# A change to a kernel

A Trainium2 kernel in Tile for eight cores. Each change is traced through the code before it is run; then its result is given, and at the end why.

## The inputs

From the reference program:

~~~python
D_MODEL = 1024
BATCH = 1
SEQ = 1024
DEPTH = 1
CHUNK = 64
N_META = 16
DN_HEADS = 8
DN_DK = 128
DN_DV = 256
DN_CONV = 4
DN_QK = DN_HEADS * DN_DK
DN_V = DN_HEADS * DN_DV
SB_HEADS = 8
SB_DH = 128
SB_W = SB_HEADS * SB_DH
SB_BLOCK = 128
D_FF = -(-8 * D_MODEL // (3 * 256)) * 256
PROJ_WIDTH = 2 * DN_QK + 2 * DN_V + 2 * DN_HEADS + 3 * SB_W + 2 * D_MODEL
RMS_EPS = 1e-6
L2_EPS = 1e-6
kernel_name = 'hybrid_gdn_stickbreak_block'
_drawn_inputs = setup_float32
def setup_float32(seed: int = 0) -> dict:
    key = jax.random.key(0)
    ks = jax.random.split(key, 20)
    f32 = jnp.float32
    def nrm(k, shape, fan_in):
        return jax.random.normal(k, shape, f32) * (fan_in ** -0.5)
    def gain(k, n):
        return 1.0 + 0.02 * jax.random.normal(k, (DEPTH, n), f32)
    dt = jnp.exp(jax.random.uniform(ks[7], (DEPTH, DN_HEADS), f32) * (math.log(0.1) - math.log(1e-3)) + math.log(1e-3))
    return {
        'x': jax.random.normal(ks[0], (BATCH, SEQ, D_MODEL), f32),
        'meta_tokens': jax.random.normal(ks[1], (N_META, D_MODEL), f32),
        'norm_mix_gain': gain(ks[2], D_MODEL),
        'w_in': nrm(ks[3], (DEPTH, D_MODEL, PROJ_WIDTH), D_MODEL),
        'conv_q': nrm(ks[4], (DEPTH, DN_CONV, DN_QK), DN_CONV),
        'conv_k': nrm(ks[5], (DEPTH, DN_CONV, DN_QK), DN_CONV),
        'conv_v': nrm(ks[6], (DEPTH, DN_CONV, DN_V), DN_CONV),
        'dn_a_log': jnp.log(jax.random.uniform(ks[8], (DEPTH, DN_HEADS), f32, 1.0, 16.0)),
        'dn_dt_bias': dt + jnp.log(-jnp.expm1(-dt)),
        'dn_out_norm_gain': gain(ks[9], DN_DV),
        'sb_q_norm_gain': gain(ks[10], SB_DH),
        'sb_k_norm_gain': gain(ks[11], SB_DH),
        'w_branch_dn': nrm(ks[12], (DEPTH, DN_V, D_MODEL), DN_V),
        'w_branch_sb': nrm(ks[13], (DEPTH, SB_W, D_MODEL), SB_W),
        'w_out': nrm(ks[14], (DEPTH, D_MODEL, D_MODEL), D_MODEL),
        'norm_ffn_gain': gain(ks[15], D_MODEL),
        'w_ffn_in': nrm(ks[16], (DEPTH, D_MODEL, 2 * D_FF), D_MODEL),
        'w_ffn_out': nrm(ks[17], (DEPTH, D_FF, D_MODEL), D_FF),
    }
def setup_float32(seed=0):
    import zlib
    import numpy as np
    out = dict(_drawn_inputs(seed))
    spreads = {}
    factors = {'norm_mix_gain': 3.92,
     'dn_out_norm_gain': 8.0,
     'sb_q_norm_gain': 24.999,
     'sb_k_norm_gain': 25.452,
     'norm_ffn_gain': 12.824}
    for name, (base, spread) in spreads.items():
        noise = np.random.default_rng([zlib.crc32(name.encode()), seed]).standard_normal(out[name].shape)
        drawn = base * np.exp(spread * noise) if base else spread * noise
        out[name] = __import__('jax').numpy.asarray(drawn.astype(out[name].dtype))
    for name, factor in factors.items():
        out[name] = (out[name] * factor).astype(out[name].dtype)
    return out
def setup_inputs():
    return {k: jnp.asarray(v).astype(jnp.bfloat16) for k, v in setup_float32(0).items()}
~~~

## The kernel

This version passes the check below. Lines that stand in the diff are not repeated here, as marked.

~~~python
from contextlib import ExitStack
import numpy as np
import ml_dtypes
import concourse.bass as bass
from concourse.bass import opposite_side
import concourse.tile as tile
from concourse import mybir
from concourse.kernels.custom_comms.mesh import tile_mesh_alltoall_device, tile_mesh_allgather_device
BF = mybir.dt.bfloat16
F32 = mybir.dt.float32
AF = mybir.ActivationFunctionType
OP = mybir.AluOpType
GROUPS = [list(range(8))]
EIGHT = ("core_a", "core_b", "hbm")
P = 128
NC = 9
T = NC * P
PAD = 112
EPS = 1e-6
NEG = -1e30
O_DQ, O_DK, O_DV, O_DZ, O_AB, O_SQ, O_SK, O_SV, O_GD, O_GS = 0, 1024, 2048, 4096, 6144, 6160, 7184, 8208, 9232, 10256
W_Q, W_K, W_V, W_SQ, W_Z, W_SK, W_SV, W_A, W_B, W_N = 0, 128, 256, 512, 640, 896, 1024, 1152, 1153, 1154
D_FF = 2816
def input_shard_spec():
    return {
        "conv_q": (None, None, EIGHT),
        "conv_k": (None, None, EIGHT),
        "conv_v": (None, None, EIGHT),
        "dn_a_log": (None, EIGHT),
        "dn_dt_bias": (None, EIGHT),
    }
def _tables():
    r = np.arange(P)
    j, i = r[:, None], r[None, :]
    t = [
        (j == i).astype(np.float32),
        (j <= i).astype(np.float32),
        np.where(j < i, 0.0, NEG),
        np.where(j <= i, 0.0, NEG),
        np.where(i < j, 0.0, NEG),
    ]
    for lv in range(7):
        b = 1 << lv
        same = (j // (2 * b)) == (i // (2 * b))
        t.append(-1.0 * (same & ((j // b) % 2 == 0) & ((i // b) % 2 == 1)))
    return np.concatenate(t, axis=1).astype(ml_dtypes.bfloat16)
R_MIX, R_FFN, R_DNG, R_SBQ, R_SBK, R_CQ, R_CK, R_CV, R_N = 0, 8, 16, 18, 19, 20, 24, 28, 36
def flat(ap):
    return ap.rearrange("p a b -> p (a b)")
def kernel(tc, ins, outs):
    nc = tc.nc
    out = outs[0]
    pid_s = nc.sync.partition_id()
    pid_p = nc.gpsimd.partition_id()
    table = nc.inline_tensor(_tables())
    NT = 12
    right = opposite_side(nc.default_side)
# ... lines 58 to 65 stand in the diff
    ):
        def DN():
            return dnp.tile([P, 512], F32, name="psd", tag="dn")
        def FL():
            return flp.tile([P, 512], F32, name="psf", tag="fl")
        def TP():
            return tpp.tile([P, 8, P], BF, name="pst", tag="tp")
        send_d = exch.tile([P, 8, 256], BF, name="send_d")
        recv_d = exch.tile([P, 8, 256], BF, name="recv_d")
        send_s = exch.tile([P, 8, P], BF, name="send_s")
        recv_s = exch.tile([P, 8, P], BF, name="recv_s")
        sgt = exch.tile([P, 16, P], BF, name="sgt")
        tab = cst.tile([P, NT, P], BF, name="tab")
        id32 = cst.tile([P, P], F32, name="id32")
        tri32 = cst.tile([P, P], F32, name="tri32")
        ones32 = cst.tile([P, P], F32, name="ones32")
        onesb = cst.tile([P, P], BF, name="onesb")
        rowsb = cst.tile([P, P], BF, name="rowsb")
        gf = cst.tile([P, R_N], F32, name="gf")
        dec = cst.tile([P, 2], BF, name="dec")
        decf = cst.tile([P, 2], F32, name="decf")
        negA = cst.tile([P, 1], F32, name="negA")
        sgain = cst.tile([P, 1], F32, name="sgain")
# ... lines 89 to 94 stand in the diff
        pG = stG.enter_context(tc.sbuf_pool(name="pG", bufs=1, side=right))
        stA = ExitStack()
        pA = stA.enter_context(tc.sbuf_pool(name="pA", bufs=1, side=right))
        def gunit(name):
            return pG.tile([P, 8, 1024], BF, name=name, tag="wG", bufs=2)
        win = ins["w_in"][0].rearrange("(k p) c -> p k c", p=P)
        xr = ins["x"][0].rearrange("(n p) d -> p n d", p=P)
        hnT = pA.tile([P, 8, T], BF, name="hnT")
        Wh = pA.tile([P, 8, W_N], BF, name="Wh")
        wab = pA.tile([P, 8, 16], BF, name="wab")
        xm = pA.tile([P, 1024], BF, name="xm")
        xall = gunit("xall")
# ... lines 107 to 120 stand in the diff
            eng = nc.scalar if r0 == R_MIX else nc.gpsimd
            eng.dma_start(out=rowsb[r0:r0 + n, :], in_=ins[name][0].rearrange("(k p) -> k p", p=P))
        nc.scalar.dma_start(out=rowsb[R_CQ:R_CQ + 4, :], in_=ins["conv_q"][0])
        nc.scalar.dma_start(out=rowsb[R_CK:R_CK + 4, :], in_=ins["conv_k"][0])
        for v in range(2):
            nc.scalar.dma_start(out=rowsb[R_CV + 4 * v:R_CV + 4 * v + 4, :], in_=ins["conv_v"][0][:, v * P:(v + 1) * P])
        nc.gpsimd.dma_start(out=dec[:, 0:1], in_=ins["dn_a_log"][:, :].to_broadcast([P, 1]))
        nc.gpsimd.dma_start(out=dec[:, 1:2], in_=ins["dn_dt_bias"][:, :].to_broadcast([P, 1]))
        def wload(dst, off, w):
            nc.sync.dma_start(out=Wh[:, :, dst:dst + w], in_=win[:, :, bass.ds(pid_s * w + off, w)])
        wload(W_K, O_DK, P)
        wload(W_Q, O_DQ, P)
        nc.sync.dma_start(out=wab[:], in_=win[:, :, O_AB:O_AB + 16])
        wload(W_V, O_DV, 256)
        wgd = gunit("wgd")
        nc.sync.dma_start(out=wgd[:], in_=win[:, :, O_GD:O_GD + 1024])
        wload(W_SQ, O_SQ, P)
        wload(W_SK, O_SK, P)
        wload(W_Z, O_DZ, 256)
        wload(W_SV, O_SV, P)
        wgs = gunit("wgs")
        nc.sync.dma_start(out=wgs[:], in_=win[:, :, O_GS:O_GS + 1024])
        nc.vector.memset(ones32[:], 1.0)
        nc.vector.memset(onesb[:], 1.0)
        nc.vector.tensor_copy(id32[:], tab[:, 0, :])
        nc.vector.tensor_copy(tri32[:], tab[:, 1, :])
        pr = TP()
        nc.tensor.transpose(pr[:, 0, :], rowsb[:], ident)
# ... lines 149 to 158 stand in the diff
        rstd = p1.tile([P, NC], F32, name="rstd")
        gmix = gf[:, R_MIX:R_MIX + 8].unsqueeze(2).to_broadcast([P, 8, P])
        for n in (1, 2, 0, 3, 4, 5, 6, 7, 8):
            xt = xm[:] if n == 0 else xall[:, n - 1, :]
            junk = pA.tile([P, 1024], BF, name="junk", tag="junk", bufs=2)
# ... lines 164 to 175 stand in the diff
            for k in range(8):
                nc.tensor.matmul(ps[:, 0:hi - lo], lhsT=Wh[:, k, woff:woff + P], rhs=hnT[:, k, lo:hi], start=(k == 0), stop=(k == 7))
        pre = pE.tile([P, 4, T], BF, name="pre")
        nc.gpsimd.memset(pre[:, :, 0:PAD], 0.0)
        kq = p1.tile([P, NC, 2, P], BF, name="kq")
        vT = p1.tile([P, 2, T], BF, name="vT", tag="t4608")
        nc.gpsimd.memset(kq[:, 0, :, :], 0.0)
        nc.gpsimd.memset(vT[:, :, 0:PAD], 0.0)
# ... lines 184 to 194 stand in the diff
            for k in range(8):
                nc.tensor.matmul(psab[:, 2 * c:2 * c + 2], lhsT=hnT[:, k, c * P:(c + 1) * P], rhs=Wh[:, k, W_A:W_A + 2], start=(k == 0), stop=(k == 7), skip_group_check=True)
        nc.vector.tensor_copy(ab[:], psab[:, 0:2 * NC].rearrange("p (c t) -> p t c", t=2))
        sqkq = pE.tile([P, NC, 2, P], BF, name="sqkq")
        for pi, (lo, hi) in enumerate(PIECES):
            for a in (1, 0):
                if a == 0 and pi == 0:
                    continue
                ps = DN()
                conv(ps, a, lo, hi)
                s = 1 - a
                if pi == 0:
                    silu = nc.scalar.activation(kq[:, 0, s, PAD:], ps[:, 0:hi - lo], AF.Silu)
                else:
                    c0 = lo // P
                    silu = nc.scalar.activation(kq[:, c0:c0 + 4, s, :], ps[:].rearrange("p (c t) -> p c t", t=P), AF.Silu)
            c0, c1 = (0, 1) if pi == 0 else (lo // P, lo // P + 4)
            nc.vector.tensor_tensor(sqkq[:, c0:c1, :, :], kq[:, c0:c1, :, :], kq[:, c0:c1, :, :], OP.mult)
        pss = DN()
        for c in range(NC):
            for s in range(2):
                nc.tensor.matmul(pss[:, 16 * s + c:16 * s + c + 1], lhsT=sqkq[:, c, s, :], rhs=onesb[:, 0:1], start=True, stop=True, skip_group_check=True)
        lnr = p1.tile([P, 2, NC], F32, name="lnr")
        sp = p1.tile([P, 2, NC], F32, name="sp")
        spa = p1.tile([P, 2, NC], F32, name="spa")
        nc.vector.tensor_scalar(ab[:, 0, :], ab[:, 0, :], decf[:, 1:2], None, OP.add)
        nc.vector.tensor_scalar_mul(ab[:, 1, :], ab[:, 1, :], -1.0)
        nc.vector.scalar_tensor_tensor(spa[:], ab[:], -1.0, ab[:], OP.mult, OP.min)
        with tc.issue_after(silu.ins):
            pre_t = nc.scalar.preload_act_table_set("natural_log_exp_and_others")
        with tc.issue_after(pre_t.ins):
            nc.scalar.activation(negA[:], decf[:, 0:1], AF.Exp)
            nc.scalar.activation(spa[:], spa[:], AF.Exp)
            nc.scalar.activation(spa[:], spa[:], AF.Ln, bias=1.0)
            nc.vector.tensor_scalar_add(lnr[:], pss[:, 0:32].rearrange("p (s c) -> p s c", s=2)[:, :, 0:NC], EPS)
            nc.scalar.activation(lnr[:], lnr[:], AF.Ln)
        nc.vector.tensor_scalar_mul(negA[:], negA[:], -1.0)
        nc.vector.scalar_tensor_tensor(sp[:], ab[:], 0.0, spa[:], OP.max, OP.add)
        g = p1.tile([P, NC], F32, name="g")
        nc.vector.tensor_scalar(g[:], sp[:, 0, :], negA[:, 0:1], None, OP.mult)
        psg = DN()
        nc.tensor.matmul(psg[:, 0:NC], lhsT=tri32[:], rhs=g[:], start=True, stop=True, skip_group_check=True)
        nc.tensor.matmul(psg[:, 16:16 + NC], lhsT=ones32[:], rhs=g[:], start=True, stop=True, skip_group_check=True)
        cols = p1.tile([P, 6, NC], F32, name="cols")
        ecol = p1.tile([P, 6, NC], F32, name="ecol")
        gc = p1.tile([P, NC], F32, name="gc")
        nc.vector.tensor_copy(gc[:], psg[:, 0:NC])
        nc.vector.tensor_copy(cols[:, 2, :], psg[:, 16:16 + NC])
        nc.vector.tensor_scalar_mul(cols[:, 4, :], sp[:, 1, :], -1.0)
        nc.vector.tensor_scalar_mul(lnr[:], lnr[:], -0.5)
        nc.vector.tensor_sub(cols[:, 5, :], lnr[:, 0, :], gc[:])
        nc.vector.tensor_add(cols[:, 0, :], gc[:], lnr[:, 0, :])
        nc.vector.tensor_add(cols[:, 0, :], cols[:, 0, :], cols[:, 4, :])
        nc.vector.scalar_tensor_tensor(cols[:, 1, :], gc[:], -0.5 * float(np.log(128.0)), lnr[:, 1, :], OP.add, OP.add)
        nc.vector.tensor_add(cols[:, 3, :], cols[:, 5, :], cols[:, 2, :])
        LA = p1.tile([P, NC, 2, P], BF, name="LA")
        for c in range(NC):
            psb = DN()
            nc.tensor.matmul(psb[:, 0:256], lhsT=ident, rhs=flat(tab[:, 2:4, :]), start=True, stop=False, skip_group_check=True)
            for s in range(2):
                nc.tensor.matmul(psb[:, s * P:(s + 1) * P], lhsT=cols[:, s, c:c + 1].to_broadcast([P, P]), rhs=id32[:], start=False, stop=(s == 1), skip_group_check=True)
            D = pA.tile([P, 256], F32, name="D", tag="D", bufs=2)
            d_last = nc.scalar.activation(D[:], psb[:, 0:256], AF.Exp, bias=cols[:, 5, c:c + 1])
            psk = DN()
            nc.tensor.matmul(psk[:, 0:256], lhsT=kq[:, c, 0, :], rhs=flat(kq[:, c, :, :]), start=True, stop=True)
            nc.vector.tensor_mul(flat(LA[:, c, :, :]), psk[:, 0:256], D[:])
        with tc.issue_after(d_last.ins):
            d_last = nc.scalar.activation(ecol[:, 0:5, :], cols[:, 0:5, :], AF.Exp)
        nc.vector.tensor_scalar_mul(ecol[:, 0, :], ecol[:, 0, :], -1.0)
        G3 = ((0, 3), (3, 6), (6, 9))
        Xt = p1.tile([P, NC, P], BF, name="Xt", tag="t2304")
        X = [Xt[:, c0:c1, :] for (c0, c1) in G3]
        Y = [p1.tile([P, 3, P], BF, name=f"Y{i}") for i in range(3)]
        def um(gi, lv):
            c0 = G3[gi][0]
            t = pA.tile([P, 3, P], BF, name="UM", tag=f"UM{gi}")
            if gi == 2:
                for q in range(3):
                    nc.gpsimd.tensor_mul(t[:, q, :], LA[:, c0 + q, 0, :], tab[:, 5 + lv, :])
            else:
                nc.vector.tensor_tensor(t[:], LA[:, c0:c0 + 3, 0, :], tab[:, 5 + lv:6 + lv, :].to_broadcast([P, 3, P]), OP.mult)
            return t
        def mm3(lhs, rhs):
            ps = DN()
            for q in range(3):
                nc.tensor.matmul(ps[:, q * P:(q + 1) * P], lhsT=lhs[:, q, :], rhs=rhs if rhs is ident else rhs[:, q, :], start=True, stop=True, skip_group_check=True)
            return ps
        i3 = tab[:, 0:1, :].to_broadcast([P, 3, P])
        for gi in range(3):
            u0 = um(gi, 0)
            ps = mm3(u0, ident)
            nc.vector.tensor_tensor(X[gi], ps[:, 0:384].rearrange("p (a b) -> p a b", b=P), i3, OP.add)
            nc.vector.tensor_tensor(Y[gi][:], u0[:], i3, OP.add)
        for lv in range(1, 7):
            for gi in range(3):
                ul = um(gi, lv)
                ps = mm3(ul, X[gi])
                Pm = pA.tile([P, 3, P], BF, name="Pm", tag=f"Pm{gi}")
                nc.scalar.copy(flat(Pm[:]), ps[:, 0:384])
                psy = mm3(Pm, Y[gi])
                if lv < 6:
                    psx = mm3(Y[gi], Pm)
                nc.vector.tensor_add(flat(Y[gi][:]), psy[:, 0:384], flat(Y[gi][:]))
# ... lines 298 to 303 stand in the diff
                proj(ps, woff, lo, hi)
                nc.scalar.copy(pre[:, a, lo:hi], ps[:, 0:hi - lo])
        with tc.issue_after(d_last.ins):
            for pi, (lo, hi) in enumerate(PIECES):
                for a in (2, 3):
                    ps = FL()
                    conv(ps, a, lo, hi)
# ... lines 311 to 316 stand in the diff
        vk = pL.tile([P, NC, 384], BF, name="vk")
        kd = pL.tile([P, NC, P], BF, name="kd")
        uw = pL.tile([P, NC, 384], BF, name="uw")
        wT = pL.tile([P, NC, P], BF, name="wT")
        GT = pL.tile([P, NC, P], BF, name="GT")
        S32 = pL.tile([P, 256], F32, name="S32")
        Sb = pL.tile([P, NC, 256], BF, name="Sb")
        oall = pL.tile([P, 8, 256], F32, name="oall")
        oss = p1.tile([P, 8], F32, name="oss")
        ors = p1.tile([P, 8], F32, name="ors")
        for c in range(NC):
            pt = TP()
            nc.tensor.transpose(pt[:, 0, :], kq[:, c, 0, :], ident)
            nc.tensor.transpose(pt[:, 1, :], vT[:, 0, c * P:(c + 1) * P], ident)
            nc.tensor.transpose(pt[:, 2, :], vT[:, 1, c * P:(c + 1) * P], ident)
            nc.vector.tensor_scalar(vk[:, c, 256:384], pt[:, 0, :], ecol[:, 0, c:c + 1], None, OP.mult)
            nc.vector.tensor_scalar(kd[:, c, :], pt[:, 0, :], ecol[:, 3, c:c + 1], None, OP.mult)
            nc.vector.tensor_scalar(vk[:, c, 0:256], flat(pt[:, 1:3, :]), ecol[:, 4, c:c + 1], None, OP.mult)
        for c in range(NC):
            if c < NC - 1:
                ps = DN()
                nc.tensor.matmul(ps[:, 0:384], lhsT=Yf[c], rhs=vk[:, c, :], start=True, stop=True)
                nc.scalar.copy(uw[:, c, :], ps[:, 0:384])
            if c > 0:
                ps = DN()
                nc.tensor.matmul(ps[:, 0:P], lhsT=vk[:, c, 256:384], rhs=Yf[c], start=True, stop=True, skip_group_check=True)
                if c < NC - 1:
                    nc.tensor.matmul(ps[:, P:2 * P], lhsT=uw[:, c, 256:384], rhs=kd[:, c, :], start=True, stop=True, skip_group_check=True)
                    nc.vector.tensor_copy(GT[:, c, :], ps[:, P:2 * P])
                nc.scalar.copy(wT[:, c, :], ps[:, 0:P])
        for c in range(NC - 1):
            ps = DN()
            nc.tensor.matmul(ps[:, 0:256], lhsT=kd[:, c, :], rhs=uw[:, c, 0:256], start=True, stop=(c == 0))
            if c == 0:
                nc.vector.tensor_copy(Sb[:, 1, :], ps[:, 0:256])
                nc.vector.tensor_copy(S32[:], ps[:, 0:256])
            else:
                nc.tensor.matmul(ps[:, 0:256], lhsT=GT[:, c, :], rhs=Sb[:, c, :], start=False, stop=True)
                nc.vector.scalar_tensor_tensor(Sb[:, c + 1, :], S32[:], ecol[:, 2, c:c + 1], ps[:, 0:256], OP.mult, OP.add)
                if c < NC - 2:
                    nc.vector.scalar_tensor_tensor(S32[:], S32[:], ecol[:, 2, c:c + 1], ps[:, 0:256], OP.mult, OP.add)
        for c in range(1, NC):
            ps = DN()
            nc.tensor.matmul(ps[:, 0:256], lhsT=Yf[c], rhs=vk[:, c, 0:256], start=True, stop=False, skip_group_check=True)
            nc.tensor.matmul(ps[:, 0:256], lhsT=wT[:, c, :], rhs=Sb[:, c, :], start=False, stop=True, skip_group_check=True)
            nc.tensor.matmul(ps[:, 256:512], lhsT=kq[:, c, 1, :], rhs=Sb[:, c, :], start=True, stop=True, skip_group_check=True)
            vn = rot.tile([P, 256], BF, name="vn", tag="vn")
            nc.vector.tensor_copy(vn[:], ps[:, 0:256])
            o1 = rot.tile([P, 256], F32, name="o1", tag="o1")
            nc.scalar.activation(o1[:], ps[:, 256:512], AF.Copy, scale=ecol[:, 1, c:c + 1])
            ps2 = DN()
            nc.tensor.matmul(ps2[:, 0:256], lhsT=LA[:, c, 1, :], rhs=vn[:], start=True, stop=True)
            nc.vector.tensor_add(oall[:, c - 1, :], ps2[:, 0:256], o1[:])
# ... lines 370 to 464 stand in the diff
        with tc.issue_after(d_last.ins):
            for i in range(8):
                nb = i + 2
# ... lines 468 to 474 stand in the diff
                    lo, hi = max(lob * P, PAD), hib * P
                    psz = FL()
                    nc.tensor.matmul(psz[:, 0:hi - lo], lhsT=qs[:, (i + 1) * P:(i + 2) * P], rhs=ks[:, lo:hi], start=True, stop=True)
                    if hib == nb:
                        nc.tensor.matmul(psz[:, hi - lo - P:hi - lo], lhsT=ident, rhs=tab[:, 4, :], start=False, stop=True, skip_group_check=True)
                    nc.scalar.activation(keep[:, lo:hi], psz[:, 0:hi - lo], AF.Sigmoid, scale=rq[:, i + 1:i + 2])
                    hib = lob
                hi = nb * P
                nc.gpsimd.memset(keep[:, hi:hi + 1], 1.0)
                rev = keep[:, PAD:hi][:, ::-1]
# ... lines 485 to 502 stand in the diff
            tc.sbuf_pool(name="rot2", bufs=1, reuse_waits="tile") as rot2,
        ):
            xown = p2.tile([P, 1024], BF, name="xown")
            nc.sync.dma_start(out=xown[:], in_=ins["x"][0, bass.ds(pid_s * P, P), :])
            wfi += [wfi_unit(p2.tile([P, 8, 1024], BF, name=f"wfi{u}"), u) for u in range(2, 4)]
            wfi += [wfi_unit(W2.tile([P, 8, 1024], BF, name=f"wfi{u}", tag=("wbd1", "wbs")[u - 4]), u) for u in range(4, 6)]
            wfo = []
            for u in range(3):
                n = min(8, 22 - 8 * u)
                t = p2.tile([P, 8, 1024], BF, name=f"wfo{u}") if u < 2 else W2.tile([P, 8, 1024], BF, name="wfo2", tag="wo")
                wfo.append(unit(t, [((n, 0, 1024), wfo_src[:, 8 * u:8 * u + n, :])]))
            mT = p2.tile([P, 8, P], BF, name="mT")
            t1 = [None, None]
            for m4 in range(2):
                psd = DN()
                for m in range(4):
                    mc = m4 * 4 + m
                    for kk in range(16):
                        nc.tensor.matmul(psd[:, m * P:(m + 1) * P], lhsT=wbd[kk // 8][:, kk % 8, mc * P:(mc + 1) * P],
                                         rhs=recv_d[:, kk // 2, (kk % 2) * P:(kk % 2 + 1) * P], start=(kk == 0), stop=(kk == 15))
                t1[m4] = rot2.tile([P, 512], F32, name="t1", tag="t1", bufs=2)
                nc.vector.tensor_mul(t1[m4][:], psd[:], flat(sgt[:, m4 * 4:m4 * 4 + 4, :]))
            for m4 in range(2):
                pse = DN()
                for m in range(4):
                    mc = m4 * 4 + m
                    for kk in range(8):
                        nc.tensor.matmul(pse[:, m * P:(m + 1) * P], lhsT=wbs[:, kk, mc * P:(mc + 1) * P],
                                         rhs=recv_s[:, kk, :], start=(kk == 0), stop=(kk == 7))
                t2 = rot2.tile([P, 512], F32, name="t2", tag="sg")
                nc.vector.tensor_mul(t2[:], pse[:], flat(sgt[:, 8 + m4 * 4:12 + m4 * 4, :]))
                nc.vector.tensor_add(flat(mT[:, m4 * 4:m4 * 4 + 4, :]), t1[m4][:], t2[:])
            hres = p2.tile([P, 1024], F32, name="hres")
            hn2 = p2.tile([P, 1024], BF, name="hn2")
            hss = p2.tile([P, 2], F32, name="hss")
            hr = p2.tile([P, 1], F32, name="hr")
            for n2 in range(2):
                psh = DN()
                for k in range(8):
                    nc.tensor.matmul(psh[:], lhsT=mT[:, k, :], rhs=wo[:, k, n2 * 512:(n2 + 1) * 512], start=(k == 0), stop=(k == 7))
                nc.vector.tensor_add(hres[:, n2 * 512:(n2 + 1) * 512], psh[:], xown[:, n2 * 512:(n2 + 1) * 512])
                nc.scalar.activation(hn2[:, n2 * 512:(n2 + 1) * 512], hres[:, n2 * 512:(n2 + 1) * 512], AF.Square, scale=1.0 / 32.0, accum_out=hss[:, n2:n2 + 1])
            nc.vector.tensor_add(hr[:], hss[:, 0:1], hss[:, 1:2])
            rsq(hr[:], hr[:])
            nc.vector.tensor_scalar(hn2[:], hres[:], hr[:, 0:1], None, OP.mult)
            pt = TP()
            for k in range(8):
                nc.tensor.transpose(pt[:, k, :], hn2[:, k * P:(k + 1) * P], ident)
            h2T = p2.tile([P, 8, P], BF, name="h2T")
            nc.vector.tensor_tensor(h2T[:], pt[:], gf[:, R_FFN:R_FFN + 8].unsqueeze(2).to_broadcast([P, 8, P]), OP.mult)
            act = p2.tile([P, 22, P], BF, name="act")
            for u, (f0, fw) in enumerate(FCH):
                nf = fw // P
                psa = DN()
                psu = DN()
                for f in range(nf):
                    for k in range(8):
                        nc.tensor.matmul(psa[:, f * P:(f + 1) * P], lhsT=wfi[u][:, k, f * P:(f + 1) * P], rhs=h2T[:, k, :], start=(k == 0), stop=(k == 7))
                for f in range(nf):
                    for k in range(8):
                        nc.tensor.matmul(psu[:, f * P:(f + 1) * P], lhsT=wfi[u][:, k, 512 + f * P:512 + (f + 1) * P], rhs=h2T[:, k, :], start=(k == 0), stop=(k == 7))
# ... lines 564 to 570 stand in the diff
                for kf in range(22):
                    nc.tensor.matmul(acc[:], lhsT=act[:, kf, :], rhs=wfo[kf // 8][:, kf % 8, n2 * 512:(n2 + 1) * 512], start=(kf == 0), stop=(kf == 21))
                nc.vector.tensor_add(res[:, n2, :], acc[:], hres[:, n2 * 512:(n2 + 1) * 512])
                tile_mesh_allgather_device(tc, every[:, n2, :, :], res[:, n2, :], "R p f -> S p R f", replica_groups=GROUPS)
                nc.sync.dma_start(out=out[0].rearrange("(r p) (n f) -> p n r f", p=P, f=512)[:, n2, :, :], in_=every[:, n2, :, :])
        st2.close()
        stG.close()
~~~

## The check

Each version is built for the chip and then run in the instruction-level simulator with its race detector on. The run must end, and the outputs must be finite and agree with the reference within bounds. A version can fail by a data race, a semaphore race, a deadlock, NaN or inf, wrong values, a read of memory that it has not written, or a refusal by the build. The simulator fills memory that was never written with NaN and refuses most reads of bytes that still belong to an earlier tile. Tile gives a tile its slot at its first write; tiles of one tag take their slots in the order in which the code first writes them, while other ready work may be reordered; a deadlock over slots is found when the kernel is built. The race detector takes semaphore waits and drains, with what follows from them, as order. Queue order serves between TensorE's matmuls and transposes, except in the row-tile case below; on another engine it does not order a compute instruction's write after an earlier compute instruction's read, whatever the distance. It also counts as data races, when nothing orders them, two engines on one PSUM bank and 32-partition quadrant, reads included; two matmuls from different row tiles of one tiling mode into one bank and quadrant; and two Pool instructions in which different Q7 cores both read or both write the same 16 partitions, the cores being counted from each operand's start partition. A wait on an engine's compute instruction covers its earlier compute instructions. Most reads of SBUF or PSUM bytes last written under another tensor's name are refused, padding included.

## Change 1, to the kernel above

~~~diff
--- before.py
+++ after.py
@@ -58,8 +58,8 @@
     with (
         tc.sbuf_pool(name="const", bufs=1) as cst,
         tc.sbuf_pool(name="exch", bufs=1) as exch,
-        tc.psum_pool(name="dn", bufs=4) as dnp,
-        tc.psum_pool(name="fl", bufs=2) as flp,
+        tc.psum_pool(name="dn", bufs=3) as dnp,
+        tc.psum_pool(name="fl", bufs=3) as flp,
         tc.psum_pool(name="tp", bufs=2) as tpp,
         nc.allow_non_contiguous_dma(reason="small columns"),
         nc.allow_low_precision(reason="bf16 compute"),
@@ -89,6 +89,7 @@
         ident = tab[:, 0, :]
         st = ExitStack()
         p1 = st.enter_context(tc.sbuf_pool(name="p1", bufs=1))
+        pS = st.enter_context(tc.sbuf_pool(name="pS", bufs=1))
         stE = ExitStack()
         pE = stE.enter_context(tc.sbuf_pool(name="pE", bufs=1))
         stG = ExitStack()
@@ -107,14 +108,15 @@
         mhalf = cst.tile([P, 8], F32, name="mhalf")
         nc.vector.memset(mhalf[:], -0.5)
         def rsq(dst, src):
-            nc.vector.tensor_scalar_add(dst, src, EPS)
+            nc.gpsimd.tensor_scalar_add(dst, src, EPS)
             nc.gpsimd.tensor_tensor(dst, dst, mhalf[:, 0:dst.shape[-1]], OP.pow)
+        nc.scalar.preload_act_table(AF.Silu)
+        nc.vector.memset(rowsb[:], 0.0)
         nc.vector.memset(xm[:], 0.0)
-        nc.vector.memset(rowsb[:], 0.0)
         nc.scalar.dma_start(out=flat(tab[:]), in_=table[:, :])
-        for h in range(4):
-            nc.sync.dma_start(out=xall[:, 2 * h:2 * h + 2, :], in_=xr[:, 2 * h:2 * h + 2, :])
-            if h == 0:
+        for h0, h1 in ((0, 1), (1, 2), (2, 4), (4, 6), (6, 8)):
+            nc.sync.dma_start(out=xall[:, h0:h1, :], in_=xr[:, h0:h1, :])
+            if h0 == 1:
                 nc.sync.dma_start(out=xm[PAD:, :], in_=ins["meta_tokens"][:, :])
         for r0, n, name in ((R_MIX, 8, "norm_mix_gain"), (R_DNG, 2, "dn_out_norm_gain"), (R_SBQ, 1, "sb_q_norm_gain"),
                             (R_SBK, 1, "sb_k_norm_gain"), (R_FFN, 8, "norm_ffn_gain")):
@@ -149,10 +151,6 @@
         nc.vector.tensor_copy(gf[:], pr[:, 0, 0:R_N])
         nc.vector.tensor_copy(decf[:], dec[:])
         nc.vector.tensor_mul(sgain[:], gf[:, R_SBQ:R_SBQ + 1], gf[:, R_SBK:R_SBK + 1])
-        diagw = pE.tile([P, 4, 4, P], BF, name="diagw")
-        for a, r0 in ((1, R_CK), (0, R_CQ), (2, R_CV), (3, R_CV + 4)):
-            for b in range(4):
-                nc.vector.tensor_scalar(diagw[:, a, b, :], ident, gf[:, r0 + b:r0 + b + 1], None, OP.mult)
         nc.gpsimd.tensor_copy(Wh[:, :, W_A:W_A + 1], wab[:, :, bass.ds(pid_p, 1)])
         nc.gpsimd.tensor_copy(Wh[:, :, W_B:W_B + 1], wab[:, :, bass.ds(pid_p + 8, 1)])
         ssq = p1.tile([P, NC], F32, name="ssq")
@@ -164,12 +162,15 @@
             nc.scalar.activation(junk[:], xt, AF.Square, scale=1.0 / 32.0, accum_out=ssq[:, n:n + 1])
             rsq(rstd[:, n:n + 1], ssq[:, n:n + 1])
             xs = pA.tile([P, 1024], BF, name="xs", tag="xs", bufs=2)
-            nc.vector.tensor_scalar(xs[:], xt, rstd[:, n:n + 1], None, OP.mult)
+            if n in (4, 6, 8):
+                nc.scalar.activation(xs[:], xt, AF.Copy, scale=rstd[:, n:n + 1])
+            else:
+                nc.vector.tensor_scalar(xs[:], xt, rstd[:, n:n + 1], None, OP.mult)
             pt = TP()
             for k in range(8):
                 nc.tensor.transpose(pt[:, k, :], xs[:, k * P:(k + 1) * P], ident)
             nc.vector.tensor_tensor(hnT[:, :, n * P:(n + 1) * P], pt[:], gmix, OP.mult)
-        own = pA.tile([P, 8, P], BF, name="own")
+        own = cst.tile([P, 8, P], BF, name="own")
         nc.gpsimd.tensor_copy(own[:], hnT[:, :, bass.ds(pid_p * P + P, P)])
         PIECES = ((PAD, P), (P, 5 * P), (5 * P, T))
         def proj(ps, woff, lo, hi):
@@ -184,11 +185,18 @@
         def conv(ps, a, lo, hi):
             for j in range(4):
                 nc.tensor.matmul(ps[:, 0:hi - lo], lhsT=diagw[:, a, j, :], rhs=pre[:, a, lo - 3 + j:hi - 3 + j], start=(j == 0), stop=(j == 3))
+        diagw = pE.tile([P, 4, 4, P], BF, name="diagw")
+        for a, r0 in ((1, R_CK), (0, R_CQ), (2, R_CV), (3, R_CV + 4)):
+            for b in range(4):
+                nc.vector.tensor_scalar(diagw[:, a, b, :], ident, gf[:, r0 + b:r0 + b + 1], None, OP.mult)
         for pi, (lo, hi) in enumerate(PIECES):
             for a, woff in ((1, W_K), (0, W_Q)):
                 ps = DN()
                 proj(ps, woff, lo, hi)
-                nc.vector.tensor_copy(pre[:, a, lo:hi], ps[:, 0:hi - lo])
+                if a == 1:
+                    nc.vector.tensor_copy(pre[:, a, lo:hi], ps[:, 0:hi - lo])
+                else:
+                    nc.scalar.copy(pre[:, a, lo:hi], ps[:, 0:hi - lo])
         psab = FL()
         ab = p1.tile([P, 2, NC], F32, name="ab")
         for c in range(NC):
@@ -298,6 +306,55 @@
                 if lv < 6:
                     nc.vector.tensor_add(flat(X[gi]), psx[:, 0:384], flat(X[gi]))
         Yf = [Y[c // 3][:, c % 3, :] for c in range(NC)]
+        zs = pS.tile([P, 8, 256], BF, name="zs")
+        vsb = pS.tile([P, NC, P], BF, name="vsb")
+        qs = pS.tile([P, T], BF, name="qs")
+        ks = pS.tile([P, T], BF, name="ks")
+        kss = p1.tile([P, NC], F32, name="kss")
+        rk = p1.tile([P, NC], F32, name="rk")
+        rq = p1.tile([P, NC], F32, name="rq")
+        for (lo, hi) in PIECES[1:]:
+            ps = FL()
+            proj(ps, W_SQ, lo, hi)
+            sqq = pA.tile([P, 512], BF, name="sqq", tag="sqq", bufs=1)
+            nc.scalar.activation(sqq[:], ps[:], AF.Square, scale=float(128.0 ** -0.5))
+            nc.vector.tensor_scalar(qs[:, lo:hi], ps[:], sgain[:, 0:1], None, OP.mult)
+            psr = FL()
+            for cc in range(4):
+                nc.tensor.matmul(psr[:, cc:cc + 1], lhsT=sqq[:, cc * P:(cc + 1) * P], rhs=onesb[:, 0:1], start=True, stop=True, skip_group_check=True)
+            c0 = lo // P
+            nc.vector.tensor_copy(rq[:, c0:c0 + 4], psr[:, 0:4])
+            rsq(rq[:, c0:c0 + 4], rq[:, c0:c0 + 4])
+            nc.vector.tensor_scalar_mul(rq[:, c0:c0 + 4], rq[:, c0:c0 + 4], -float(128.0 ** -0.5))
+        for c in range(NC):
+            ps = FL()
+            w0 = 256 if c == 0 else 0
+            if c == 0:
+                for k in range(8):
+                    nc.tensor.matmul(ps[:, 256:384], lhsT=hnT[:, k, 0:P], rhs=Wh[:, k, W_SK:W_SK + P], start=(k == 0), stop=(k == 7), skip_group_check=True)
+                for k in range(8):
+                    nc.tensor.matmul(ps[:, 384:512], lhsT=hnT[:, k, 0:P], rhs=Wh[:, k, W_SV:W_SV + P], start=(k == 0), stop=(k == 7), skip_group_check=True)
+            else:
+                for k in range(8):
+                    nc.tensor.matmul(ps[:], lhsT=hnT[:, k, c * P:(c + 1) * P], rhs=Wh[:, k, W_Z:W_Z + 512], start=(k == 0), stop=(k == 7))
+            jk = pA.tile([P, P], BF, name="jks", tag="jks", bufs=2)
+            nc.scalar.activation(jk[:], ps[:, 256:384], AF.Square, scale=float(128.0 ** -0.5), accum_out=kss[:, c:c + 1])
+            ktok = pA.tile([P, P], F32, name="ktok", tag="ktok", bufs=2)
+            nc.scalar.copy(ktok[:], ps[:, 256:384])
+            nc.scalar.copy(vsb[:, c, :], ps[:, 384:512])
+            if c > 0:
+                nc.scalar.copy(zs[:, c - 1, :], ps[:, 0:256])
+            rsq(rk[:, c:c + 1], kss[:, c:c + 1])
+            ksn = pA.tile([P, P], BF, name="ksn", tag="ksn", bufs=2)
+            nc.vector.tensor_scalar(ksn[:], ktok[:], rk[:, c:c + 1], None, OP.mult)
+            pt = TP()
+            nc.tensor.transpose(pt[:, 0, :], ksn[:], ident)
+            nc.vector.tensor_copy(ks[:, c * P:(c + 1) * P], pt[:, 0, :])
+        with tc.issue_after(d_last.ins):
+            for h in range(2):
+                zg = pA.tile([P, 4, 256], BF, name="zg", tag="zg")
+                nc.scalar.activation(zg[:], zs[:, 4 * h:4 * h + 4, :], AF.Sigmoid)
+                nc.vector.tensor_mul(zs[:, 4 * h:4 * h + 4, :], zs[:, 4 * h:4 * h + 4, :], zg[:])
         for pi, (lo, hi) in enumerate(PIECES):
             for a, woff in ((2, W_V), (3, W_V + P)):
                 ps = FL()
@@ -311,6 +368,27 @@
                     sv_ = pA.tile([P, 512], F32, name="sv_", tag="sv_", bufs=2)
                     nc.scalar.activation(sv_[:, 0:hi - lo], ps[:, 0:hi - lo], AF.Sigmoid)
                     nc.vector.tensor_mul(vT[:, a - 2, lo:hi], ps[:, 0:hi - lo], sv_[:, 0:hi - lo])
+        stA.close()
+        st2 = ExitStack()
+        W2 = st2.enter_context(tc.sbuf_pool(name="W2", bufs=1, side=right, reuse_waits="tile"))
+        def unit(t, pieces):
+            for dst, src in pieces:
+                nc.sync.dma_start(out=t[:, 0:dst[0], dst[1]:dst[2]], in_=src)
+            return t
+        def w2(name):
+            return W2.tile([P, 8, 1024], BF, name=name, tag=name)
+        wbd_src = ins["w_branch_dn"][0].rearrange("(k p) c -> p k c", p=P)
+        wfi_src = ins["w_ffn_in"][0].rearrange("(k p) c -> p k c", p=P)
+        wfo_src = ins["w_ffn_out"][0].rearrange("(k p) c -> p k c", p=P)
+        ALL = (8, 0, 1024)
+        FCH = [(512 * u, min(512, D_FF - 512 * u)) for u in range(6)]
+        def wfi_unit(t, u):
+            f0, fw = FCH[u]
+            return unit(t, [((8, 0, fw), wfi_src[:, :, f0:f0 + fw]), ((8, 512, 512 + fw), wfi_src[:, :, D_FF + f0:D_FF + f0 + fw])])
+        wbd = [unit(w2(f"wbd{h}"), [(ALL, wbd_src[:, 8 * h:8 * h + 8, :])]) for h in range(2)]
+        wbs = unit(w2("wbs"), [(ALL, ins["w_branch_sb"][0].rearrange("(k p) c -> p k c", p=P))])
+        wo = unit(w2("wo"), [(ALL, ins["w_out"][0].rearrange("(k p) c -> p k c", p=P))])
+        wfi = [wfi_unit(gunit(f"wfi{u}"), u) for u in range(2)]
         stE.close()
         pL = st.enter_context(tc.sbuf_pool(name="pL", bufs=1, reuse_waits="tile"))
         rot = st.enter_context(tc.sbuf_pool(name="rot", bufs=2, reuse_waits="tile"))
@@ -370,95 +448,16 @@
             jk = rot.tile([P, 256], BF, name="jk", tag="jk")
             nc.scalar.activation(jk[:], oall[:, c - 1, :], AF.Square, scale=1.0 / 16.0, accum_out=oss[:, c - 1:c])
             rsq(ors[:, c - 1:c], oss[:, c - 1:c])
-        with tc.issue_after(d_last.ins):
-            for gi, wg in enumerate((wgd, wgs)):
-                for m4 in range(2):
-                    ps = FL()
-                    for m in range(4):
-                        mc = m4 * 4 + m
-                        for k in range(8):
-                            nc.tensor.matmul(ps[:, m * P:(m + 1) * P], lhsT=wg[:, k, mc * P:(mc + 1) * P], rhs=own[:, k, :], start=(k == 0), stop=(k == 7), skip_group_check=True)
-                    nc.scalar.activation(sgt[:, gi * 8 + m4 * 4:gi * 8 + m4 * 4 + 4, :], ps[:].rearrange("p (a b) -> p a b", b=P), AF.Sigmoid)
-        zs = pL.tile([P, 8, 256], BF, name="zs")
-        vsb = pL.tile([P, NC, P], BF, name="vsb")
-        qs = pL.tile([P, T], BF, name="qs")
-        ks = pL.tile([P, T], BF, name="ks")
-        kss = p1.tile([P, NC], F32, name="kss")
-        rk = p1.tile([P, NC], F32, name="rk")
-        rq = p1.tile([P, NC], F32, name="rq")
-        rqp = FL()
-        for (lo, hi) in PIECES[1:]:
-            ps = FL()
-            proj(ps, W_SQ, lo, hi)
-            sqq = pA.tile([P, 512], BF, name="sqq", tag="sqq", bufs=1)
-            nc.scalar.activation(sqq[:], ps[:], AF.Square, scale=float(128.0 ** -0.5))
-            nc.vector.tensor_scalar(qs[:, lo:hi], ps[:], sgain[:, 0:1], None, OP.mult)
-            psr = DN()
-            for cc in range(4):
-                nc.tensor.matmul(psr[:, cc:cc + 1], lhsT=sqq[:, cc * P:(cc + 1) * P], rhs=onesb[:, 0:1], start=True, stop=True, skip_group_check=True)
-            c0 = lo // P
-            nc.vector.tensor_copy(rq[:, c0:c0 + 4], psr[:, 0:4])
-            rsq(rq[:, c0:c0 + 4], rq[:, c0:c0 + 4])
-            nc.vector.tensor_scalar_mul(rq[:, c0:c0 + 4], rq[:, c0:c0 + 4], -float(128.0 ** -0.5))
-        with tc.issue_after(d_last.ins):
-            for c in range(NC):
-                ps = FL()
-                w0 = 256 if c == 0 else 0
-                if c == 0:
-                    for k in range(8):
-                        nc.tensor.matmul(ps[:, 256:384], lhsT=hnT[:, k, 0:P], rhs=Wh[:, k, W_SK:W_SK + P], start=(k == 0), stop=(k == 7), skip_group_check=True)
-                    for k in range(8):
-                        nc.tensor.matmul(ps[:, 384:512], lhsT=hnT[:, k, 0:P], rhs=Wh[:, k, W_SV:W_SV + P], start=(k == 0), stop=(k == 7), skip_group_check=True)
-                else:
-                    for k in range(8):
-                        nc.tensor.matmul(ps[:], lhsT=hnT[:, k, c * P:(c + 1) * P], rhs=Wh[:, k, W_Z:W_Z + 512], start=(k == 0), stop=(k == 7))
-                jk = rot.tile([P, P], BF, name="jks", tag="jks")
-                nc.scalar.activation(jk[:], ps[:, 256:384], AF.Square, scale=float(128.0 ** -0.5), accum_out=kss[:, c:c + 1])
-                ktok = rot.tile([P, P], F32, name="ktok", tag="ktok")
-                nc.vector.tensor_copy(ktok[:], ps[:, 256:384])
-                nc.vector.tensor_copy(vsb[:, c, :], ps[:, 384:512])
-                if c > 0:
-                    zg = pA.tile([P, 256], F32, name="zg", tag="zg", bufs=2)
-                    nc.scalar.activation(zg[:], ps[:, 0:256], AF.Sigmoid)
-                    nc.vector.tensor_mul(zs[:, c - 1, :], ps[:, 0:256], zg[:])
-                rsq(rk[:, c:c + 1], kss[:, c:c + 1])
-                ksn = rot.tile([P, P], BF, name="ksn", tag="ksn")
-                nc.vector.tensor_scalar(ksn[:], ktok[:], rk[:, c:c + 1], None, OP.mult)
-                pt = TP()
-                nc.tensor.transpose(pt[:, 0, :], ksn[:], ident)
-                nc.vector.tensor_copy(ks[:, c * P:(c + 1) * P], pt[:, 0, :])
-        stA.close()
-        st2 = ExitStack()
-        W2 = st2.enter_context(tc.sbuf_pool(name="W2", bufs=1, side=right, reuse_waits="tile"))
-        def unit(t, pieces):
-            for dst, src in pieces:
-                nc.sync.dma_start(out=t[:, 0:dst[0], dst[1]:dst[2]], in_=src)
-            return t
-        def w2(name):
-            return W2.tile([P, 8, 1024], BF, name=name, tag=name)
-        wbd_src = ins["w_branch_dn"][0].rearrange("(k p) c -> p k c", p=P)
-        wfi_src = ins["w_ffn_in"][0].rearrange("(k p) c -> p k c", p=P)
-        wfo_src = ins["w_ffn_out"][0].rearrange("(k p) c -> p k c", p=P)
-        ALL = (8, 0, 1024)
-        FCH = [(512 * u, min(512, D_FF - 512 * u)) for u in range(6)]
-        def wfi_unit(t, u):
-            f0, fw = FCH[u]
-            return unit(t, [((8, 0, fw), wfi_src[:, :, f0:f0 + fw]), ((8, 512, 512 + fw), wfi_src[:, :, D_FF + f0:D_FF + f0 + fw])])
-        wbd = [unit(w2(f"wbd{h}"), [(ALL, wbd_src[:, 8 * h:8 * h + 8, :])]) for h in range(2)]
-        wbs = unit(w2("wbs"), [(ALL, ins["w_branch_sb"][0].rearrange("(k p) c -> p k c", p=P))])
-        wo = unit(w2("wo"), [(ALL, ins["w_out"][0].rearrange("(k p) c -> p k c", p=P))])
-        wfi = [wfi_unit(gunit(f"wfi{u}"), u) for u in range(2)]
-        with tc.high_priority(offset=400):
-            for c in range(8):
-                og = rot.tile([P, 256], BF, name="og", tag="og")
-                nc.vector.scalar_tensor_tensor(og[:], oall[:, c, :], ors[:, c:c + 1], zs[:, c, :], OP.mult, OP.mult)
-                pt = TP()
-                for v in range(2):
-                    nc.tensor.transpose(pt[:, v, :], og[:, v * P:(v + 1) * P], ident)
-                for v in range(2):
-                    nc.scalar.activation(send_d[:, c, v * P:(v + 1) * P], pt[:, v, :], AF.Copy, scale=gf[:, R_DNG + v:R_DNG + v + 1])
+        for c in range(8):
+            og = rot.tile([P, 256], BF, name="og", tag="og")
+            nc.vector.scalar_tensor_tensor(og[:], oall[:, c, :], ors[:, c:c + 1], zs[:, c, :], OP.mult, OP.mult)
+            pt = TP()
+            for v in range(2):
+                nc.tensor.transpose(pt[:, v, :], og[:, v * P:(v + 1) * P], ident)
+            for v in range(2):
+                nc.scalar.activation(send_d[:, c, v * P:(v + 1) * P], pt[:, v, :], AF.Copy, scale=gf[:, R_DNG + v:R_DNG + v + 1])
         tile_mesh_alltoall_device(tc, recv_d[:], send_d[:], replica_groups=GROUPS)
-        wsbt = p1.tile([P, 2, T], BF, name="wsbt", tag="t4608")
+        wsbt = pS.tile([P, 2, T], BF, name="wsbt")
         wsb = [wsbt[:, q, :] for q in range(2)]
         for q in range(2):
             nc.gpsimd.memset(wsb[q][:, 0:PAD], 0.0)
@@ -468,7 +467,7 @@
                 width = nb * P - PAD
                 npc = (width + 511) // 512
                 per = (nb + npc - 1) // npc
-                keep = rot.tile([P, T + 1], F32, name="keep", tag="keep")
+                keep = pS.tile([P, T + 1], F32, name="keep", tag="keep", bufs=2)
                 hib = nb
                 while hib > 0:
                     lob = max(0, hib - per)
@@ -485,18 +484,30 @@
                 nc.vector.tensor_tensor_scan(rev, rev, rev, 1.0, OP.mult, OP.bypass)
                 w = wsb[i % 2]
                 nc.gpsimd.tensor_sub(w[:, PAD:hi], keep[:, PAD + 1:hi + 1], keep[:, PAD:hi])
-                wtt = p1.tile([P, NC, P], BF, name="wtt", tag="t2304")
+                wtt = pS.tile([P, NC, P], BF, name="wtt", tag="wtt", bufs=2)
                 for b0 in range(0, nb, 8):
                     b1 = min(nb, b0 + 8)
                     pt = TP()
                     for b in range(b0, b1):
                         nc.tensor.transpose(pt[:, b - b0, :], w[:, b * P:(b + 1) * P], ident)
-                    nc.vector.tensor_copy(wtt[:, b0:b1, :], pt[:, 0:b1 - b0, :])
+                    if i % 2:
+                        nc.scalar.copy(wtt[:, b0:b1, :], pt[:, 0:b1 - b0, :])
+                    else:
+                        nc.vector.tensor_copy(wtt[:, b0:b1, :], pt[:, 0:b1 - b0, :])
                 pso = FL()
                 for b in range(nb):
                     nc.tensor.matmul(pso[:, 0:P], lhsT=vsb[:, b, :], rhs=wtt[:, b, :], start=(b == 0), stop=(b == nb - 1))
                 nc.scalar.copy(send_s[:, i, :], pso[:, 0:P])
         tile_mesh_alltoall_device(tc, recv_s[:], send_s[:], replica_groups=GROUPS)
+        with tc.issue_after(d_last.ins):
+            for gi, wg in enumerate((wgd, wgs)):
+                for m4 in range(2):
+                    ps = FL()
+                    for m in range(4):
+                        mc = m4 * 4 + m
+                        for k in range(8):
+                            nc.tensor.matmul(ps[:, m * P:(m + 1) * P], lhsT=wg[:, k, mc * P:(mc + 1) * P], rhs=own[:, k, :], start=(k == 0), stop=(k == 7), skip_group_check=True)
+                    nc.scalar.activation(sgt[:, gi * 8 + m4 * 4:gi * 8 + m4 * 4 + 4, :], ps[:].rearrange("p (a b) -> p a b", b=P), AF.Sigmoid)
         st.close()
         with (
             tc.sbuf_pool(name="p2", bufs=1, reuse_waits="tile") as p2,
@@ -564,7 +575,7 @@
                 sg = rot2.tile([P, 512], F32, name="sg", tag="sg")
                 nc.scalar.activation(sg[:, 0:fw], psa[:, 0:fw], AF.Silu)
                 nc.vector.tensor_mul(flat(act[:, 4 * u:4 * u + nf, :]), psu[:, 0:fw], sg[:, 0:fw])
-            res = p2.tile([P, 2, 512], BF, name="res")
+            res = rot2.tile([P, 2, 512], BF, name="res", tag="t1", bufs=2)
             every = W2.tile([P, 2, 8, 512], BF, name="every", tag="wbd0")
             for n2 in range(2):
                 acc = FL()
~~~

### Trace

1. Hunks in order.
- PSUM pools: dn 4 to 3, fl 2 to 3, tp stays 2.
- New left pool pS, between p1 and pE in the stack.
- `rsq` adds EPS on gpsimd; `preload_act_table(AF.Silu)` is new; rowsb's memset goes ahead of xm's; x is loaded in five pieces.
- diagw's block moves below `conv`.
- xs for n = 4, 6, 8 goes to ScalarE.
- own moves from pA to cst.
- pre for a = 0 is copied by ScalarE.
- The q/k/v/z block moves ahead of the value convolution; zs, vsb, qs, ks go to pS; zs is gated later through zg.
- stA.close, W2 and the weight loads (wfi0 and wfi1 in tag wG included) move before stE.close.
- high_priority goes; wsbt, keep, wtt go to pS; odd wtt copies go to ScalarE.
- The gate block moves after the second alltoall.
- res takes rot2 tag t1.

2. PSUM count: 3 + 3 + 2 = 8 one-bank tiles, the eight banks of a partition. A TP tile is 8·128·2 = 2048 bytes. It fits.

3. Can three DN slots jam? In the level loop `ps = mm3(ul, X[gi])` is freed by the Pm copy; psy and psx then coexist, because the Y add must follow psx's read of Y. That is two. In the decay loop psb and psk make two; pss goes once lnr is written, psg after the gc and cols copies. The output loop holds ps and ps2; the FFN holds psa and psu. None needs a fourth.

4. FL in code order: psab, the query pairs, nine z tiles, the value projections and convolutions, psz/pso, four gate tiles, two acc tiles. In a query trip ps and psr are both FL; psr needs sqq, which needs only ps, so two of three are held. z tiles for c = 0, 4, 8 are freed by Square and copies that need no later FL. The convolutions wait on d_last, whose chain runs back through cols, ab and psab, an earlier FL. No circle forms.

5. TP order: the z transposes precede the vk ones, then og, then wtt, then hn2. ksn needs only rk and ktok; og needs oall, ors, zs; wtt's source needs qs, ks, keep. Nothing earlier waits on a later TP tile.

6. Tag wG, two slots: xall takes slot 0, wgd 1, wgs 0 after xall, wfi0 1, wfi1 0. Now `wfi = [wfi_unit(gunit(f"wfi{u}"), u) ...]` stands before the gate that reads `wg[:, k, ...]`. Does wfi0 wait for a reader that waits for wfi0? wgd's release depends on all its accessors, the later gate matmuls among them. Those need wgd, own, an FL slot after pso, and d_last on ScalarE. pso needs vsb and wtt; none of these needs wfi0, nor does the first four W2 loads' completion. wfi0 is first read in the FFN. It is a late load, not a cycle, even if later SP loads queue behind it, because the gate has no SP work after wgs.

7. own and closed pools: the gate now runs after stA.close, but own is in cst and wgd/wgs in pG, closed last. Other pA users (hnT, Wh, sqq, sv_, jks, ktok, ksn, zg among them) all stand before stA.close. W2 has `reuse_waits="tile"`, so its DMAs wait for the pA tiles beneath. On the left, pE closes above pS, then pL opens: nesting holds.

8. Space, in bytes per partition with 32-byte padding, from printed allocations. cst: 3072 + 1536 + 512 + 160 + 160 + 2048 = 7488. exch: 16384. p1: 19776. pS: 4096 + 3·2304 + 4608 + 2·4640 + 2·2304 = 29504. pL: 34560. rot: 2·2560 = 5120. Left 112832. Right: pG 32768 + W2 65536 = 98304. Total 211136 against 208 KiB = 212992, so 1856 spare. The SBUF page gives that usable size only as approximate, so the tail is compared too: p2 83520 + rot2 6144 + cst/exch 23872 + right 98304 = 211840. Before, own was not in cst and res was in p2, both 2048, giving the same 211840. That height was already built, and the new middle peak lies below it.

9. res in tag t1: t1 is 512·4 = 2048 and res 2·512·2 = 2048. Tag order is t1[0], t1[1], res; res waits for t1[0]'s last read, the mT add, long before the acc add. The allgather and its read of res hold the slot to the end.

10. `rsq` on Pool: sources ssq, rq, kss, oss, hr are all SBUF; rq comes out of psr by VectorE first. Is the Pool-to-Pool pair ordered? Tile tracks the read-after-write and adds the wait that orders the pair; both start at partition 0, so each core reads what it wrote itself besides. The GPSIMD reference in the Trainium skill warns only of reads of a different core's partitions.

11. First writes. x pieces 0, 1, 2–3, 4–5, 6–7 cover xall; xm's meta rows follow its memset. qs is written on 128..1151 and read from (i+1)·128, i = 0..7. ks covers 0..1151; vsb c = 0..8; zs c−1 = 0..7. kss column 0 comes from zero and meta rows. diagw is called only after its block, a name resolved at call time. wsb columns 0..111 are memset, 112..hi written, hi = nb·128: 256 at i = 0, 1152 at i = 7; wtt reads b < nb.

12. ScalarE operands: `AF.Copy, scale=rstd[:, n:n+1]` is an fp32 per-partition scale, which the instruction takes. The odd wtt copies read bf16 PSUM and write SBUF; PSUM narrow-write rules are untouched. `preload_act_table` has no definition printed; the Trainium skill does not say more.

13. Values: zs now stores z as bf16, zg = sigmoid of that as bf16, then the product. For h = 0 columns 0..3, h = 1 columns 4..7; zg has one slot and the second half waits. The extra rounding is about 2^-9 relative, like the other bf16 steps. Losing high_priority changes ordering choices only.

14. Weighing: no certain fault was found. The riskiest new access is wfi0's load into wgd's slot ahead of the gate in code. It is closed by the gate's operands `lhsT=wg[...]` and `rhs=own[:, k, :]`, neither depending on wfi0, with release following every accessor. What remains is the tight SBUF total and the preload call. The forecast is a pass.

Verdict before the run: it passes the check (chance of passing: 85 in 100).

### Result

The version passed the check.

## Why change 1 passed

A near version was refused by the build:

~~~text
ValueError: Not enough space for pool "rot2" with 6 kb per partition, max_allocated=0 in MemoryType.SB. There was 4.96875 kb per partition left
Pool allocated at kernel.py:580
~~~

From that version to this one:

~~~diff
--- before.py
+++ after.py
@@ -576,5 +576,5 @@
                 nc.scalar.activation(sg[:, 0:fw], psa[:, 0:fw], AF.Silu)
                 nc.vector.tensor_mul(flat(act[:, 4 * u:4 * u + nf, :]), psu[:, 0:fw], sg[:, 0:fw])
-            res = p2.tile([P, 2, 512], BF, name="res")
+            res = rot2.tile([P, 2, 512], BF, name="res", tag="t1", bufs=2)
             every = W2.tile([P, 2, 8, 512], BF, name="every", tag="wbd0")
             for n2 in range(2):
~~~

The rule, given by the message, is that a pool must fit in the bytes left when it opens. The tightest place is the opening of `rot2`: `const`, `exch`, `p2`, `pG` and `W2` are all live there.

This change moves `own` (8·128·2 = 2048 bytes) from `pA`, closed by then, into `cst`, which stays live. In the kernel before the change, that position of `own` is what let `res` sit in `p2`.

The near version keeps `res` in `p2`. The printed allocations give 23872 + 98304 + 85568 = 207744, so 5248 bytes of 208 KiB would remain. The message reports 4.96875 kb, 5088 bytes, against 6144 needed: 1056 short. The remaining 160 bytes are not explained by the printed lines.

The line that keeps it right is `res = rot2.tile([P, 2, 512], BF, name="res", tag="t1", bufs=2)`. A `t1` tile is 512·4 = 2048 bytes and `res` is 2·512·2 = 2048, so tag `t1` stays at two slots and `rot2` at 6144 while `p2` loses 2048. Then 7136 bytes remain and `rot2` fits with 992 over.

Sharing is sound: `res` follows two `t1` tiles and takes the slot of `t1[0]`, whose last read is the `mT` add, on which `res` depends through the FFN.

The trace in hindsight. The forecast was right. Step 8 decided it, by comparing the tail's height with the kernel already built, and step 9 closed the shared slot.

Step 8 is false in one figure: "so 1856 spare". The message leaves 5088 bytes where the printed sum gives 5248, so 160 fewer are to be had; the middle peak then has 1696 spare, if the same 160 hold there. Its 211136 and 211840 recount correctly.

The limit itself rested on a page's approximate size. Step 12 rested on `preload_act_table`, which is not printed. The pass settles both doubts left open in step 14, the SBUF total and the preload call, for build and simulator; a chip was not run.

To carry over. When a tile moves into a pool that lives to the end, add up the latest pool opening in bytes, and check that a tile put under an existing tag neither enlarges its slots nor waits on a reader that depends on it.
